# adaLN transformer block: Fourier mixing, windowed grouped-query attention, gates and feed-forward

A Trainium2 kernel in Tile, and a series of changes to it. Each change is traced through the code, then its result is given.

The kernel normalises and modulates 1152 tokens, then runs a Fourier mixer, windowed attention over four groups of nine token tiles, a gated merge and a squared-ReLU feed-forward. Most matrix products run on TensorE as three float32r products of high and low halves that `split`, `load_act` and similar code produce, with sums in PSUM banks. The adaLN columns that are needed later come from `msteps`, a list of small steps that `mod_step` pops between other work; eleven steps make one block, which accumulates in a `macc` tile, is transposed and reduced, and ends in `mods` and, for some blocks, `s2`. Each section opens its own SBUF pool (`p2`, `p1`, `p3`, `pw`), and `zpool[0]` names the pool from which steps and gate units take tiles. Tile derives all waits from the tiles' reads and writes and hands a slot on after its last accessor.

## The inputs

The reference program's inputs, by name, type and shape:

~~~text
x_prompt: float32 [1, 128, 1024]
x_sample: float32 [1, 1024, 1024]
c: float32 [1, 1024]
cache_k: float32 [1, 1, 128, 4, 64]
cache_v: float32 [1, 1, 128, 4, 64]
c_ctx: float32 [1024]
w_ada: float32 [1, 1024, 6144]
b_ada: float32 [1, 6144]
norm1_g: float32 [1, 1024]
norm2_g: float32 [1, 1024]
w_in: float32 [1, 1024, 4096]
sink: float32 [1, 16]
w_fo: float32 [1, 512, 1024]
w_ao: float32 [1, 1024, 1024]
w_out: float32 [1, 1024, 1024]
w_ff1: float32 [1, 1024, 4096]
w_ff2: float32 [1, 4096, 1024]
final_g: float32 [1024]
~~~

## The kernel

This version passes the check below. Parts that the changes do not touch are left out, as marked.

~~~python
import math
from contextlib import ExitStack
import numpy as np
import concourse.bass as bass
import concourse.tile as tile
from concourse import mybir
from concourse._compat import with_exitstack
F32 = mybir.dt.float32
F32R = mybir.dt.float32r
BF16 = mybir.dt.bfloat16
AF = mybir.ActivationFunctionType
ALU = mybir.AluOpType
PSUM = bass.MemoryType.PSUM
DRAM = bass.MemoryType.DRAM
P = 128
D = 1024
NLAT = 1024
NT = 1152
NTT = NT // P
KC = D // P
GRID_W = 64
HD = 64
HALF = HD // 2
NG = 4
QPK = 4
FW = 512
OFF_Q = FW
OFF_KV = FW + 1024
OFF_GF = OFF_KV + 512
OFF_GA = OFF_GF + 1024
DFF = 4096
EPS = 1e-6
NEG = -1e30
CH = 384
NJ = NT // CH
PIECES = ((0, 384, 0), (384, 384, 0), (768, 256, 0), (1024, 128, 1))
KT_ORDER = (0, 1, "c", 2, 3, "c", 4, 5, "c", 6, 7, "x")
KWIN = {0: (0, 3), 1: (0, 4), 2: (1, 4), 3: (3, 4), 4: (4, 4), 5: (6, 4), 6: (7, 4), 7: (8, 3), 8: (11, 1)}
FILL_F = 2
FILL_0 = 3
SKIP = 14
FILL_KV = 5
MOD_F = (3, 3, 3, 2)
NF = 6
NF2 = 4
MOD_1 = 2
MOD_2 = 1
MOD_3 = 4
MOD_W = 2
MWIN = {0: 3, 1: 1, 2: 1, 3: 1, 4: 1, 5: 1, 6: 1, 7: 0, 8: 2}
@with_exitstack
def backbone_kernel(
# ... lines 53 to 58 left out
    cache_v: bass.AP,
    w_ada: bass.AP,
    w_in: bass.AP,
    sink: bass.AP,
# ... lines 63 to 76 left out
):
    nc = tc.nc
    uid = [0]
    def nm(s):
        uid[0] += 1
        return f"{s}_{uid[0]}"
    const = ctx.enter_context(tc.tile_pool(name="const", bufs=1))
    wp = ctx.enter_context(tc.tile_pool(name="wp", bufs=1))
    bp = ctx.enter_context(tc.tile_pool(name="bp", bufs=8))
    dp = ctx.enter_context(tc.tile_pool(name="dp", bufs=1, space=DRAM))
    pmm = ctx.enter_context(tc.tile_pool(name="pmm", bufs=2, space=PSUM))
    def slot(tag, dt=F32R, pool=bp):
        return pool.tile([P, NT], dt, tag=tag, name=nm(tag))
    def mmt():
        return pmm.tile([P, 512], F32, tag="mm", name=nm("mm"))
    att_d = dp.tile([KC, P, NT], F32, name="att_d")
    f_d = dp.tile([4, P, NT], F32, name="f_d")
    z_d = dp.tile([16, P, NT], F32, name="z_d")
    kr_d = dp.tile([P, 10, NG, HD], F32, name="kr_d")
    vh_d = dp.tile([P, 10, NG, 2, HD], F32, name="vh_d")
    x1_d = dp.tile([NTT, P, D], F32, name="x1_d")
    hid_d = dp.tile([DFF // P, P, NT], F32, name="hid_d")
    ga_d = dp.tile([4, D], F32, name="ga_d")
    def sub(eng, dst, raw, hi):
        eng.tensor_tensor(dst, raw, hi.bitcast(F32), ALU.subtract)
    def split(raw, shape, lo_eng=None):
        hi = wp.tile(shape, F32R, tag="whi", name=nm("whi"), bufs=3)
        lo = wp.tile(shape, F32R, tag="wlo", name=nm("wlo"), bufs=3)
        nc.scalar.copy(hi, raw)
        sub(lo_eng or nc.vector, lo, raw, hi)
        return hi, lo
    def raw_w(shape):
        return wp.tile(shape, F32, tag="wraw", name=nm("wraw"), bufs=2)
    def load_w(src, r0, nk, c0, ncol):
        raw = raw_w([P, nk, ncol])
        nc.sync.dma_start(raw, src[r0 * P : (r0 + nk) * P, c0 : c0 + ncol].rearrange("(k p) n -> p k n", p=P))
        return split(raw, [P, nk, ncol])
    ident = const.tile([P, P], F32, name="ident")
    nc.sync.dma_start(ident, ident_in)
    ones = const.tile([P, P], F32, name="ones")
    nc.vector.memset(ones, 1.0)
    quads = const.tile([P, P], F32, name="quads")
    pairsum = const.tile([4, 2], F32, name="pairsum")
    cols = const.tile([P, 80], F32, name="cols")
    siluc = const.tile([P, 2, KC], F32, name="siluc")
    mods = const.tile([P, 48, 2], F32, name="mods")
    s1 = const.tile([P, KC, 2], F32, name="s1")
    s2 = const.tile([P, KC, 2], F32, name="s2")
    def mod(k, m, tok):
        return mods[:, k * 8 + m, tok : tok + 1]
    def rsqrt_small(dst, ssq, n):
        v = const.tile([P, n], F32, tag="rs_v", name=nm("rs_v"), bufs=2)
        a = const.tile([P, n], F32, tag="rs_a", name=nm("rs_a"), bufs=2)
        nc.vector.tensor_scalar(v, ssq, 1.0 / D, EPS, ALU.mult, ALU.add)
        nc.scalar.activation(a, v, AF.Sqrt)
        nc.vector.reciprocal(a, a)
        nc.vector.tensor_tensor(dst, a, a, ALU.mult)
        nc.vector.tensor_tensor(dst, dst, v, ALU.mult)
        nc.vector.tensor_scalar(dst, dst, -0.5, 1.5, ALU.mult, ALU.add)
        nc.vector.tensor_tensor(dst, dst, a, ALU.mult)
    def bcast_chunk(ssq3, bc, ps):
        rs = const.tile([P, 3], F32, tag="rs_r", name=nm("rs_r"), bufs=2)
        rsqrt_small(rs, ssq3, 3)
        for t in range(3):
            dg = zpool[0].tile([P, P], F32, tag="diag", name=nm("diag"), bufs=2)
            nc.vector.tensor_scalar(dg, ident, rs[:, t : t + 1], None, ALU.mult)
            nc.tensor.matmul(ps[:, t * P : (t + 1) * P], ones, dg, start=True, stop=True)
        nc.scalar.copy(bc, ps[:, :CH])
    def mm3(out, ah, al, bh, bl, start, stop):
        nc.tensor.matmul(out, ah, bh, start=start, stop=False)
        nc.tensor.matmul(out, ah, bl, start=False, stop=False)
        return nc.tensor.matmul(out, al, bh, start=False, stop=stop).ins
    def gemm_unit(ps, j, ws, xs, o=None, w=CH):
        o = j * CH if o is None else o
        r = slice(o, o + w)
        n = len(ws)
        for k in range(n):
            (wh, wl), (xh, xl) = ws[k], xs[k]
            mm3(ps[:, :w], wh, wl, xh[:, r], xl[:, r], k == 0, k == n - 1)
    def wcols(blk, nk):
        return [(blk[0][:, k, :], blk[1][:, k, :]) for k in range(nk)]
    h_hi = [slot("b0") if m < 4 else slot("b1") for m in range(KC)]
    h_lo = [slot("b0") if m < 4 else slot("b1") for m in range(KC)]
    hs = list(zip(h_hi, h_lo))
    ROUNDS = ((0, 1, 2, 3, 4, 5), (6, 7, 8))
    def tok_proj_round(tiles, c0, bank, evac, before=None):
        ps = {}
        ahead = 2
        if before is not None:
            for k in range(ahead):
                before(k)
        for k in range(KC):
            if before is not None and k + ahead < KC:
                before(k + ahead)
            if k % 2 == 0:
                wh, wl = load_w(w_in, k, 2, c0, 512)
            for t in tiles:
                if k == 0:
                    ps[t] = bank()
                r = slice(t * P, (t + 1) * P)
                a, b = h_hi[k][:, r], h_lo[k][:, r]
                kk = k % 2
                nc.tensor.matmul(ps[t], a, wh[:, kk, :], start=(k == 0), stop=False)
                nc.tensor.matmul(ps[t], a, wl[:, kk, :], start=False, stop=False)
                last = nc.tensor.matmul(ps[t], b, wh[:, kk, :], start=False, stop=(k == KC - 1))
        if evac is None:
            return ps
        for t in tiles:
            evac(t, ps[t])
        return last.ins
    zpool = [None]
    ZB = [2]
    def mod_blocks():
        for blk in range(4, 12):
            st = {}
            for k in range(11):
                def step(blk=blk, k=k, st=st):
                    if k == 0:
                        st["a"] = zpool[0].tile([P, 2, 512], F32, tag="macc", name=nm("macc"), bufs=1)
                    acc = st["a"]
                    if k < 8:
                        wa = zpool[0].tile([P, 512], F32, tag="mraw", name=nm("mraw"), bufs=3)
                        nc.sync.dma_start(wa, w_ada[k * P : (k + 1) * P, blk * 512 : (blk + 1) * 512])
                        for tok in range(2):
                            sc_ = siluc[:, tok, k : k + 1]
                            if k == 0:
                                nc.vector.tensor_scalar(acc[:, tok, :], wa, sc_, None, ALU.mult)
                            else:
                                nc.vector.scalar_tensor_tensor(
                                    acc[:, tok, :], wa, sc_, acc[:, tok, :], ALU.mult, ALU.add
                                )
                        return
                    if k == 8:
                        st["r"] = const.tile([P, 2, 16], F32, tag="red", name=nm("red"), bufs=1)
                    red = st["r"]
                    if k < 10:
                        tok = k - 8
                        tr = zpool[0].tile([P, 512], F32, tag="mraw", name=nm("mraw"), bufs=3)
                        nc.vector.transpose(tr, acc[:, tok, :])
                        nc.vector.tensor_reduce(
                            red[:, tok, :], tr.rearrange("p (c j) -> p c j", j=32), mybir.AxisListType.X, ALU.add
                        )
                        return
                    pm = mmt()
                    nc.tensor.matmul(pm[:, 0:32], quads, red.rearrange("p t c -> p (t c)"), start=True, stop=True)
                    pv = pm[:, 0:32].rearrange("p (t m q) -> p m t q", t=2, m=4)
                    for q in range(4):
                        pr = slice(32 * q, 32 * q + 32)
                        nc.vector.tensor_tensor(
                            mods[pr, blk * 4 : blk * 4 + 4, :],
                            pv[pr, :, :, q],
                            cols[pr, 16 + blk * 4 : 20 + blk * 4].unsqueeze(2).to_broadcast([32, 4, 2]),
                            ALU.add,
                        )
                    if blk in (8, 9):
                        b0 = (blk - 8) * 4
                        sv = s2[:, b0 : b0 + 4, :]
                        nc.vector.tensor_scalar(sv, mods[:, 32 + b0 : 36 + b0, :], 1.0, None, ALU.add)
                        nc.vector.tensor_tensor(
                            sv, sv, cols[:, 72 + b0 : 76 + b0].unsqueeze(2).to_broadcast([P, 4, 2]), ALU.mult
                        )
                yield step
    msteps = list(mod_blocks())
    def mod_step(n):
        for _ in range(n):
            if msteps:
                msteps.pop(0)()
    with ExitStack() as sf:
        qa = sf.enter_context(tc.tile_pool(name="qa", bufs=6, space=PSUM))
        def bank6():
            return qa.tile([P, 512], F32, tag="x", name=nm("x"))
        def evac_u(t, ps):
            nc.scalar.copy(u[:, t, :], ps)
        with ExitStack() as s0:
            p0 = s0.enter_context(tc.tile_pool(name="p0", bufs=1))
            rows_sb = p0.tile([80, P], F32, name="rows_sb")
            nc.sync.dma_start(rows_sb, rows)
            xnT = p0.tile([P, KC, NT], F32, name="xnT")
            ssq = p0.tile([P, 10], F32, name="ssq")
            rstd1 = p0.tile([P, 10], F32, name="rstd1")
            ps = mmt()
            nc.tensor.transpose(ps[:, :80], rows_sb, ident[:80, :80])
            nc.vector.tensor_copy(cols, ps[:, :80])
            nc.vector.tensor_tensor(pairsum, ident[0:4, 0:4:2], ident[0:4, 1:4:2], ALU.add)
            sl = p0.tile([P, 16], F32, name="sl")
            nc.scalar.activation(sl, cols[:, 0:16], AF.Exp, scale=-1.0)
            warm = p0.tile([P, 1], F32, name="warm")
            nc.scalar.activation(warm, sl[:, 0:1], AF.Sqrt)
            nc.vector.tensor_scalar(sl, sl, 1.0, None, ALU.add)
            nc.vector.reciprocal(sl, sl)
            nc.vector.tensor_tensor(siluc.rearrange("p t k -> p (t k)"), cols[:, 0:16], sl, ALU.mult)
            c4 = p0.tile([P, KC, 2, 2], F32R, name="c4")
            sil_kt = siluc.rearrange("p t k -> p k t")
            nc.vector.tensor_copy(c4[:, :, :, 0], sil_kt)
            sub(nc.vector, c4[:, :, :, 1], sil_kt, c4[:, :, :, 0])
            crep = p0.tile([P, KC, 32, 4], F32R, name="crep")
            for k in range(KC):
                nc.vector.tensor_copy(
                    crep[:, k], c4.bitcast(F32)[:, k].rearrange("p a b -> p (a b)").unsqueeze(1).to_broadcast([P, 32, 4])
                )
            raws = {}
            def wada_load(m):
                raws[m] = []
                for hf in range(2):
                    raw = p0.tile([P, 4, 2, P], F32, tag="wada", name=nm("wada"), bufs=4)
                    for e in range(2):
                        nc.sync.dma_start(
                            raw[:, :, e, :],
                            w_ada[hf * 512 : (hf + 1) * 512, e * D + m * P : e * D + (m + 1) * P].rearrange(
                                "(k p) n -> p k n", p=P
                            ),
                        )
                    raws[m].append(raw)
            for t0 in range(0, NTT, 3):
                xts = []
                for t in range(t0, t0 + 3):
                    xt = p0.tile([P, D], F32, tag="xt", name=nm("xt"), bufs=9)
                    nc.sync.dma_start(xt, x_lat[t * P : (t + 1) * P, :] if t < 8 else x_ctx)
                    sq = p0.tile([P, D], BF16, tag="sq", name=nm("sq"), bufs=1)
                    nc.scalar.activation(sq, xt, AF.Square, accum_out=ssq[:, t : t + 1])
                    xts.append(xt)
                rsqrt_small(rstd1[:, t0 : t0 + 3], ssq[:, t0 : t0 + 3], 3)
                for t, xt in zip(range(t0, t0 + 3), xts):
                    if t % 3 == 1:
                        nc.gpsimd.tensor_scalar(xt, xt, rstd1[:, t : t + 1], 1.0, ALU.mult, ALU.mult)
                    else:
                        nc.vector.tensor_scalar(xt, xt, rstd1[:, t : t + 1], None, ALU.mult)
                    for hh in range(2):
                        ps = bank6()
                        for m in range(4):
                            mm = hh * 4 + m
                            nc.tensor.transpose(ps[:, m * P : (m + 1) * P], xt[:, mm * P : (mm + 1) * P], ident)
                        (nc.scalar.copy if hh else nc.vector.tensor_copy)(
                            xnT[:, hh * 4 : hh * 4 + 4, t * P : (t + 1) * P], ps.rearrange("p (m t) -> p m t", m=4)
                        )
            def make_h(m):
# ... lines 313 to 340 left out
                mr = p0.tile([4, 256], F32, tag="mr", name=nm("mr"), bufs=2)
# ... lines 342 to 359 left out
        p2 = sf.enter_context(tc.tile_pool(name="p2", bufs=1))
        u = p2.tile([P, NTT, FW], F32, name="u")
# ... lines 362 to 364 left out
        def gate_units():
            for m in range(16):
                blk = []
                for j in range(NJ):
                    def emit(m=m, j=j, blk=blk):
                        if j == 0:
                            blk.append(load_w(w_in, 0, KC, OFF_GF + m * P, P))
                        ps = mmt()
                        gemm_unit(ps, j, wcols(blk[0], KC), hs)
                        z = zpool[0].tile([P, CH], F32, tag="z", name=nm("z"), bufs=ZB[0])
                        nc.scalar.copy(z, ps[:, :CH])
                        nc.sync.dma_start(z_d[m][:, j * CH : (j + 1) * CH], z)
# ... lines 377 to 384 left out
        gates = list(gate_units())
        def filler(n, after=None):
            for _ in range(n):
                if gates:
                    if after is None:
                        gates.pop(0)()
                    else:
                        with tc.issue_after(after):
                            gates.pop(0)()
        filler(FILL_0)
        NDFT = 3328
        dhi = p2.tile([P, NDFT], F32R, name="dhi")
        dlo = p2.tile([P, NDFT], F32R, name="dlo")
# ... lines 398 to 405 left out
        for gi in range(4):
            ug = u[:, :, gi * P : (gi + 1) * P]
            st = p2.tile([P, 9, P], F32, tag="st", name=nm("st"), bufs=1)
            e4 = p2.tile([P, 4, P], F32, tag="e4", name=nm("e4"), bufs=1)
            e2 = p2.tile([P, 2, P], F32, tag="e2", name=nm("e2"), bufs=1)
# ... lines 411 to 417 left out
            sth = p2.tile([P, 9, P], F32R, tag="sth", name=nm("sth"), bufs=1)
            stl = p2.tile([P, 9, P], F32R, tag="stl", name=nm("stl"), bufs=1)
# ... lines 420 to 432 left out
            pqh = p2.tile([P, 2, 512], F32R, tag="pqh", name=nm("pqh"), bufs=1)
            pql = p2.tile([P, 2, 512], F32R, tag="pql", name=nm("pql"), bufs=1)
            pxh = p2.tile([P, 258], F32R, tag="pxh", name=nm("pxh"), bufs=1)
            pxl = p2.tile([P, 258], F32R, tag="pxl", name=nm("pxl"), bufs=1)
            for src, o, n, f0, fs in ((pa, 0, 256, 1, 2), (pb, 0, 128, 2, 4), (pb, 256, 64, 4, 8), (pb, 384, 64, 0, 8)):
                sv = src[:, o : o + 2 * n].rearrange("p (a k) -> p a k", a=2)
                dh_, dl_ = pqh[:, :, f0:512:fs], pql[:, :, f0:512:fs]
                nc.scalar.copy(dh_, sv)
                sub(nc.vector, dl_, sv, dh_)
            nc.scalar.copy(pxh[:, 0:256], px[:, 0:256])
            sub(nc.vector, pxl[:, 0:256], px[:, 0:256], pxh[:, 0:256])
# ... lines 444 to 446 left out
            pc, pd, pe = bank6(), bank6(), bank6()
            mm3(pc, cc[0], cc[1], pqh[:, 0], pql[:, 0], True, True)
            mm3(pd, sc[0], sc[1], pqh[:, 1], pql[:, 1], True, True)
            mm3(pe[:, 0:128], cc[0], cc[1], pxh[:, 0:128], pxl[:, 0:128], True, False)
            mm3(pe[:, 0:128], sc[0], sc[1], pxh[:, 128:256], pxl[:, 128:256], False, True)
            mm3(pe[:, 128:130], cc[0], cc[1], pxh[:, 256:258], pxl[:, 256:258], True, True)
            sq_ = p2.tile([P, 512], F32, tag="sq_", name=nm("sq_"), bufs=1)
            nc.scalar.copy(sq_, pd)
            f = p2.tile([P, NT], F32, tag="f", name=nm("f"), bufs=1)
# ... lines 456 to 461 left out
            filler(FILL_F, anchor)
            mod_step(MOD_F[gi])
    with ExitStack() as s1x:
        p1 = s1x.enter_context(tc.tile_pool(name="p1", bufs=1))
        zpool[0] = p1
        identr = p1.tile([P, P], F32R, name="identr")
        nc.scalar.copy(identr, ident)
        mask = p1.tile([P, 6 * P], F32, name="mask")
        nc.sync.dma_start(mask, mask_in)
        rope = p1.tile([P, 2, 8, HD], F32, name="rope")
        nc.sync.dma_start(rope, rope_in)
        sink_sb = p1.tile([P, 16], F32, name="sink_sb")
        nc.sync.dma_start(sink_sb, sink)
        sink8 = p1.tile([P, 16], F32, name="sink8")
        nc.vector.tensor_scalar(sink8, sink_sb, 8.0, None, ALU.mult)
        def apply_rope(dst, src, t, hi=None):
            a = p1.tile([P, 4, HD], F32, tag="ra", name=nm("ra"), bufs=2)
            b = p1.tile([P, 4, HD], F32, tag="rb", name=nm("rb"), bufs=1)
            nc.vector.tensor_tensor(a, src, rope[:, 0, t, :].unsqueeze(1).to_broadcast([P, 4, HD]), ALU.mult)
            sw = src.rearrange("p h (d two) -> p h d two", two=2)
            sn = rope[:, 1, t, :].unsqueeze(1).to_broadcast([P, 4, HD])
            nc.vector.tensor_tensor(
                b.rearrange("p h (d two) -> p h d two", two=2),
                sw[:, :, :, ::-1],
                sn.rearrange("p h (d two) -> p h d two", two=2),
                ALU.mult,
            )
            nc.vector.tensor_tensor(dst, a, b, ALU.add)
            if hi is not None:
                nc.vector.tensor_tensor(hi, a, b, ALU.add)
        def put_v(src, t):
            vv = p1.tile([P, NG, 2, HD], F32R, tag="qhl", name=nm("qhl"), bufs=2)
            nc.scalar.copy(vv[:, :, 0, :], src)
            sub(nc.vector, vv[:, :, 1, :], src, vv[:, :, 0, :])
            nc.sync.dma_start(vh_d[:, t], vv.bitcast(F32))
        with ExitStack() as skv:
            qk = skv.enter_context(tc.tile_pool(name="qk", bufs=6, space=PSUM))
            def bankk():
                return qk.tile([P, 512], F32, tag="x", name=nm("x"))
            def evac_kv(t, ps):
# ... lines 502 to 504 left out
                kr = p1.tile([P, NG, HD], F32, tag="qr", name=nm("qr"), bufs=2)
                if t < 8:
                    apply_rope(kr, kps, t)
                else:
                    nc.scalar.copy(kr, kps)
                    nc.sync.dma_start(out_k, kr)
                    vo = p1.tile([P, NG, HD], F32, tag="ra", name=nm("ra"), bufs=2)
# ... lines 512 to 514 left out
            vc = p1.tile([P, NG, HD], F32, tag="ra", name=nm("ra"), bufs=2)
            nc.sync.dma_start(vc, cache_v)
            put_v(vc, 9)
            kc_ = p1.tile([P, NG, HD], F32, tag="qr", name=nm("qr"), bufs=2)
            nc.sync.dma_start(kc_, cache_k)
            nc.sync.dma_start(kr_d[:, 9], kc_)
            tok_proj_round(ROUNDS[0], OFF_KV, bankk, evac_kv)
            anchor = tok_proj_round(ROUNDS[1], OFF_KV, bankk, evac_kv)
            filler(FILL_KV, anchor)
        q1 = s1x.enter_context(tc.tile_pool(name="q1", bufs=1, space=PSUM))
        def load_q(g):
            out = []
            for hf in range(2):
                raw = raw_w([P, 4, 256])
                c0 = OFF_Q + g * 256
                nc.sync.dma_start(raw, w_in[hf * 512 : (hf + 1) * 512, c0 : c0 + 256].rearrange("(k p) n -> p k n", p=P))
                hi = p1.tile([P, 4, 256], F32R, tag="qwh", name=nm("qwh"), bufs=2)
                lo = p1.tile([P, 4, 256], F32R, tag="qwl", name=nm("qwl"), bufs=2)
                nc.scalar.copy(hi, raw)
                sub(nc.vector, lo, raw, hi)
                out.append((hi, lo))
            return out
        def attention_q(g, i, qw):
            psq = q1.tile([P, 512], F32, tag="q", name=nm("q"), bufs=1)
# ... lines 539 to 543 left out
            qr = p1.tile([P, 4, HD], F32, tag="qr", name=nm("qr"), bufs=2)
            qhl = p1.tile([P, 4, 2, HD], F32R, tag="qhl", name=nm("qhl"), bufs=2)
            if i < 8:
                apply_rope(qr, qsrc, i, qhl[:, :, 0, :])
            else:
                nc.scalar.copy(qr, qsrc)
                nc.scalar.copy(qhl[:, :, 0, :], qsrc)
            sub(nc.vector, qhl[:, :, 1, :], qr, qhl[:, :, 0, :])
            psT = q1.tile([P, 512], F32R, tag="ptp", name=nm("ptp"), bufs=2)
# ... lines 553 to 557 left out
            qT = p1.tile([P, 4, P], F32R, tag="qT", name=nm("qT"), bufs=2)
            nc.scalar.copy(qT.rearrange("p h t -> p (h t)"), psT)
            return qT, anchor
        def attention_scores(g, i, qT):
            k0, nb = KWIN[i]
            n = nb * P
            m0 = MWIN[i] * P
            pts = []
            for pr in range(2):
                pt = p1.tile([P, 2, 516], F32, tag="pt", name=nm("pt"), bufs=4)
                mx = p1.tile([P, 8], F32, tag="mx", name=nm("mx"), bufs=4)
                h0 = g * 4 + pr * 2
                nc.gpsimd.tensor_copy(pt[:, :, n : n + 1], sink8[:, h0 : h0 + 2].unsqueeze(2))
                for e in range(2):
                    h = pr * 2 + e
                    sp = q1.tile([P, 512], F32, tag="s", name=nm("s"), bufs=2)
                    nc.tensor.matmul(sp[:, :n], qT[:, h, :], kth[:, k0 * P : k0 * P + n], start=True, stop=False)
                    nc.tensor.matmul(sp[:, :n], qT[:, h, :], ktl[:, k0 * P : k0 * P + n], start=False, stop=True)
                    nc.vector.tensor_tensor_reduce(
                        out=pt[:, e, :n],
# ... lines 578 to 584 left out
                    )
                nc.vector.tensor_scalar(mx[:, 2:4], mx[:, 0:2], -0.125, None, ALU.mult)
                for e in range(2):
                    nc.scalar.activation(
# ... lines 589 to 596 left out
                for e in range(2):
                    nc.gpsimd.tensor_scalar(pt[:, e, :n], pt[:, e, :n], mx[:, 6 + e : 7 + e], 1.0, ALU.mult, ALU.mult)
                pts.append(pt)
            return pts
        def attention_out(g, i, pts, vg):
            k0, nb = KWIN[i]
            for pr, pt in enumerate(pts):
                po = q1.tile([P, 512], F32, tag="o", name=nm("o"), bufs=1)
                nh = (nb + 1) // 2
                for hb in range(nh):
                    bl = list(range(hb * 2, min(nb, hb * 2 + 2)))
                    pst = q1.tile([P, 2, 2, P], F32, tag="ptp", name=nm("ptp"), bufs=2)
                    for bi, b in enumerate(bl):
                        for e in range(2):
                            nc.tensor.transpose(pst[:, bi, e, :], pt[:, e, b * P : (b + 1) * P], ident)
                    ph = p1.tile([P, 2, 2 * P], F32R, tag="ph", name=nm("ph"), bufs=3)
                    pl = p1.tile([P, 2, 2 * P], F32R, tag="pl", name=nm("pl"), bufs=3)
                    w = len(bl)
                    src = pst.rearrange("p b e t -> p b (e t)")[:, :w]
                    nc.scalar.copy(ph[:, :w], src)
                    sub(nc.vector, pl[:, :w], src, ph[:, :w])
                    for bi, b in enumerate(bl):
                        kb = {"c": 9, "x": 8}.get(KT_ORDER[k0 + b], KT_ORDER[k0 + b])
                        vst = vg[:, kb].rearrange("p a d -> p (a d)")
                        nc.tensor.matmul(po[:, :256], vst, ph[:, bi, :], start=(b == 0), stop=False)
                        nc.tensor.matmul(po[:, :256], vst, pl[:, bi, :], start=False, stop=(b == nb - 1))
                ot = p1.tile([P, P], F32, tag="ot", name=nm("ot"), bufs=2)
                at = p1.tile([P, P], F32, tag="at", name=nm("at"), bufs=2)
                nc.scalar.copy(ot[0:64], po[64:128, 0:128])
                nc.scalar.copy(ot[64:128], po[0:64, 128:256])
                nc.vector.tensor_tensor(at[0:64], po[0:64, 0:128], ot[0:64], ALU.add)
                nc.vector.tensor_tensor(at[64:128], po[64:128, 128:256], ot[64:128], ALU.add)
                nc.sync.dma_start(att_d[2 * g + pr][:, i * P : (i + 1) * P], at)
        kth = p1.tile([P, 12 * P], F32R, name="kth")
        ktl = p1.tile([P, 12 * P], F32R, name="ktl")
        def load_kv(g):
            kd = p1.tile([P, 10, 2, HD], F32, tag="kd", name=nm("kd"), bufs=1)
            for e in range(2):
                nc.sync.dma_start(kd[:, :, e, :], kr_d[:, :, g, :])
            vg = p1.tile([P, 10, 2, HD], F32R, tag="vg", name=nm("vg"), bufs=2)
            nc.gpsimd.dma_start(vg, vh_d[:, :, g])
            return kd, vg
        def put_k(kd, q):
            pk = q1.tile([P, 512], F32, tag="ptp", name=nm("ptp"), bufs=2)
            for b in range(4):
                kb = {"c": 9, "x": 8}.get(KT_ORDER[q * 4 + b], KT_ORDER[q * 4 + b])
                nc.tensor.transpose(pk[:, b * P : (b + 1) * P], kd[:, kb].rearrange("p a d -> p (a d)"), ident)
            sl_ = slice(q * 512, (q + 1) * 512)
            nc.scalar.copy(kth[:, sl_], pk)
            sub(nc.vector, ktl[:, sl_], pk, kth[:, sl_])
        fx, part, wfo = [], [], []
        def load_fx():
            wfo.append(load_w(w_fo, 0, 4, 0, 2 * P))
            fx.extend((slot("b0"), slot("b0")) for m in range(4))
            for m in range(0, 4, 2):
                for j in range(NJ):
# ... lines 653 to 662 left out
        def f_unit(n):
            for _ in range(min(n, len(funits))):
                m, j = funits.pop(0)
                if m % 2 == 0 and j == 0 and m:
                    wfo[0] = load_w(w_fo, 0, 4, m * P, 2 * P)
                wh, wl = wfo[0]
# ... lines 669 to 677 left out
        nxt = attention_q(0, 0, qw)
        pending = None
        for s, (g, i) in enumerate(units):
            qT, anchor = nxt
# ... lines 682 to 687 left out
            pts = attention_scores(g, i, qT)
            if i == 0 and g:
                put_k(kv[g][0], 2)
            if g + 1 < NG:
# ... lines 692 to 694 left out
                    put_k(kv[g + 1][0], 0)
                if i == 7:
                    put_k(kv[g + 1][0], 1)
            if pending is not None:
                attention_out(*pending)
                if s % SKIP:
                    filler(1, anchor)
# ... lines 702 to 709 left out
    q3 = ctx.enter_context(tc.tile_pool(name="q3", bufs=6, space=PSUM))
    ZB[0] = 6
    def gt():
        return q3.tile([P, 512], F32, tag="x", name=nm("x"))
    fbank[0] = gt
    ms = []
    with ExitStack() as sao:
        p3 = sao.enter_context(tc.tile_pool(name="p3", bufs=1))
        ep = sao.enter_context(tc.tile_pool(name="ep", bufs=8))
        zpool[0] = p3
        def zload(src, j):
            z = p3.tile([P, CH], F32, tag="z", name=nm("z"), bufs=7)
            nc.sync.dma_start(z, src[:, j * CH : (j + 1) * CH])
            return z
        def load_act(src, hi, lo):
            for j in range(NJ):
                r = slice(j * CH, (j + 1) * CH)
                z = zload(src, j)
                nc.scalar.copy(hi[:, r], z)
                sub(nc.vector, lo[:, r], z, hi[:, r])
            return hi, lo
        att = []
        for m in range(KC):
            att.append(load_act(att_d[m], slot("e0", pool=ep), slot("e1", pool=ep)))
            f_unit(3)
            mod_step(MOD_1)
        f_unit(24)
        for m in range(KC):
            blk = load_w(w_ao, 0, KC, m * P, P)
            mh = slot("b0")
            zs = []
            for j in range(NJ):
                r = slice(j * CH, (j + 1) * CH)
                ps = gt()
                gemm_unit(ps, j, wcols(blk, KC), att)
                z = zload(z_d[8 + m], j)
                nc.scalar.activation(z, z, AF.Sigmoid)
                nc.vector.tensor_tensor(z, ps[:, :CH], z, ALU.mult)
                zf = zload(z_d[m], j)
                nc.scalar.activation(zf, zf, AF.Sigmoid)
                nc.gpsimd.tensor_tensor(zf, zf, part[m][:, r], ALU.mult)
                nc.gpsimd.tensor_tensor(z, z, zf, ALU.add)
                nc.scalar.copy(mh[:, r], z)
                zs.append(z)
                mod_step(MOD_2)
            ml = slot("b1")
            for j, z in enumerate(zs):
                r = slice(j * CH, (j + 1) * CH)
                sub(nc.vector, ml[:, r], z, mh[:, r])
            ms.append((mh, ml))
        mod_step(MOD_3)
    def ga_rows(k, row):
        for tok in range(2):
            nc.sync.dma_start(ga_d[row + tok].rearrange("(m p) -> p m", p=P), mods[:, k * 8 : k * 8 + 8, tok])
    def ga_load(pool, row, tag):
        out = []
        for tok in range(2):
            g = pool.tile([P, D], F32, tag=tag, name=nm(tag), bufs=2)
            nc.sync.dma_start(g, ga_d[row + tok].partition_broadcast(P))
            out.append(g)
        return out
    ga_rows(2, 0)
    srp = ctx.enter_context(tc.tile_pool(name="srp", bufs=1, reuse_waits="tile"))
    def stage():
        return srp.tile([P, NT], F32, tag="sr", name=nm("sr"), bufs=2)
    HB = 512
    ff1 = ExitStack()
    py = ff1.enter_context(tc.tile_pool(name="py", bufs=1, reuse_waits="tile"))
    def ytile(dt=F32):
        return py.tile([P, 4, HB], dt, tag="y", name=nm("y"), bufs=5)
    yr = [[ytile() for _ in range(2)] for _ in range(2)]
    cth = py.tile([P, KC, P], F32R, name="cth")
    ctl = py.tile([P, KC, P], F32R, name="ctl")
    with ExitStack() as swo:
        pw = swo.enter_context(tc.tile_pool(name="pw", bufs=1, reuse_waits="tile"))
        zpool[0] = pw
        ga1 = ga_load(pw, 0, "ga")
        for grp in ((0, 1, 2), (3, 4, 5), (6, 7, 8)):
            xts = {}
            for t in grp:
                xts[t] = pw.tile([P, D], F32, tag="xt", name=nm("xt"), bufs=3)
                nc.sync.dma_start(xts[t], x_lat[t * P : (t + 1) * P, :] if t < 8 else x_ctx)
            banks = {(t, h): gt() for t in grp for h in range(2)}
            def wout_mm(t, h, k, w):
                r = slice(t * P, (t + 1) * P)
                c = slice(h * HB, (h + 1) * HB)
                mh, ml = ms[k]
                wh, wl = w
                ps = banks[t, h]
                nc.tensor.matmul(ps, mh[:, r], wh[:, 0, c], start=(k == 0), stop=False)
                nc.tensor.matmul(ps, mh[:, r], wl[:, 0, c], start=False, stop=False)
                nc.tensor.matmul(ps, ml[:, r], wh[:, 0, c], start=False, stop=(k == KC - 1))
# ... lines 802 to 811 left out
            for t in grp:
                tok = 0 if t < 8 else 1
                xt = xts[t]
                sq2 = const.tile([P, 4], F32, tag="sq2", name=nm("sq2"), bufs=3)
                for h in range(2):
# ... lines 817 to 819 left out
                    tmp = pw.tile([P, HB], F32, tag="tmp", name=nm("tmp"), bufs=2)
# ... lines 821 to 825 left out
                rs = const.tile([P, 1], F32, tag="rs3", name=nm("rs3"), bufs=3)
                rsqrt_small(rs, sq2[:, 2:3], 1)
                hn = pw.tile([P, D], F32, tag="hn", name=nm("hn"), bufs=2)
                nc.scalar.activation(hn[:, :HB], xt[:, :HB], AF.Copy, scale=rs)
                nc.vector.tensor_scalar(hn[:, HB:], xt[:, HB:], rs, None, ALU.mult)
                if t == 8:
                    craw = pw.tile([P, KC, P], F32, tag="xt", name=nm("xt"), bufs=3)
# ... lines 833 to 852 left out
    pf = ff1.enter_context(tc.tile_pool(name="pf", bufs=1, reuse_waits="tile"))
    def unit_bp():
        hs_ = [slot("b0")[:, : 2 * HB].rearrange("p (a n) -> p a n", a=2) for _ in range(2)]
        ls_ = [slot("b1")[:, : 2 * HB].rearrange("p (a n) -> p a n", a=2) for _ in range(2)]
        return hs_, ls_
    def unit_pf():
        hs_ = [pf.tile([P, 2, HB], F32R, tag="xu", name=nm("xu"), bufs=4) for _ in range(2)]
        ls_ = [pf.tile([P, 2, HB], F32R, tag="xu", name=nm("xu"), bufs=4) for _ in range(2)]
        return hs_, ls_
    def unit_y():
        h_, l_ = ytile(F32R), ytile(F32R)
        return [h_[:, 0:2], h_[:, 2:4]], [l_[:, 0:2], l_[:, 2:4]]
    def t_split(raw, units):
        hs_, ls_ = units
        for e in range(2):
            rv = raw[:, 2 * e : 2 * e + 2]
            nc.scalar.copy(hs_[e], rv)
            sub(nc.vector, ls_[e], rv, hs_[e])
        return [(hs_[k // 2][:, k % 2], ls_[k // 2][:, k % 2]) for k in range(4)]
    (y11, y12), (y21, y22) = yr
    T = {}
    raws = {}
    wu = {}
    def ff1_load(p):
        raws[p] = []
        for kh in range(2):
            raw = raw_w([P, 4, 256])
            nc.sync.dma_start(
                raw, w_ff1[kh * 512 : (kh + 1) * 512, p * 256 : (p + 1) * 256].rearrange("(k p) n -> p k n", p=P)
            )
            raws[p].append(raw)
    def ff1_ab(p):
        r0, r1 = raws[p]
        wu[p] = {"u1": split(r0, [P, 4, 256]), "u2": split(r1, [P, 4, 256])}
    def ff1_sums(p):
        r0, r1 = raws.pop(p)
        sa = stage()[:, : 2 * HB].rearrange("p (a k n) -> p a k n", a=2, k=4)
        sb = stage()[:, : 2 * HB].rearrange("p (a k n) -> p a k n", a=2, k=4)
        a11, a21, a12, a22 = r0[:, :, 0:P], r0[:, :, P:], r1[:, :, 0:P], r1[:, :, P:]
        nc.gpsimd.tensor_tensor(sa[:, 0], a21, a22, ALU.add)
        nc.gpsimd.tensor_tensor(sa[:, 1], sa[:, 0], a11, ALU.subtract)
        nc.gpsimd.tensor_tensor(sb[:, 0], a11, a21, ALU.subtract)
        nc.gpsimd.tensor_tensor(sb[:, 1], a12, sa[:, 1], ALU.subtract)
        return sa, sb
    def ff1_c(p, sums):
        sa, sb = sums
        u3 = split(sa.rearrange("p a k n -> p (a k n)"), [P, 2 * HB])
        h4 = pf.tile([P, 2 * HB], F32R, tag="w4h", name=nm("w4h"))
        l4 = pf.tile([P, 2 * HB], F32R, tag="w4l", name=nm("w4l"))
# ... lines 902 to 907 left out
    def wsel(p, i):
        u = wu[p]
        if i in (1, 2, 4):
            h_, l_ = u["u1"] if i == 1 else u["u2"]
            c = slice(P, 2 * P) if i == 4 else slice(0, P)
            return [(h_[:, k, c], l_[:, k, c]) for k in range(4)]
        h_, l_ = u["u3"] if i in (5, 6) else u["u4"]
        e = {5: 0, 6: 1, 7: 0, 3: 1}[i]
        return [(h_[:, e, k], l_[:, e, k]) for k in range(4)]
    def prod(ps, p, i, cont=False):
        for k, ((wh, wl), (xh, xl)) in enumerate(zip(wsel(p, i), T[i])):
            nc.tensor.matmul(ps, wh, xh, start=(k == 0 and not cont), stop=False, skip_group_check=cont)
            nc.tensor.matmul(ps, wh, xl, start=False, stop=False, skip_group_check=cont)
            nc.tensor.matmul(ps, wl, xh, start=False, stop=(k == 3), skip_group_check=cont)
    def otile(n=HB):
        return pf.tile([P, HB], F32, tag="o", name=nm("o"), bufs=9)[:, :n]
    def hid_out(v, f, half):
        nc.gpsimd.tensor_tensor(v, v, v, ALU.mult)
        nc.sync.dma_start(hid_d[f][:, half * HB : (half + 1) * HB], v)
    st = {}
    def step_p1(p):
        st[p] = {"a": gt()}
        prod(st[p]["a"], p, 1)
        st[p]["p1"] = otile()
        nc.scalar.copy(st[p]["p1"], st[p]["a"])
    def step_p2(p):
        a = st[p]["a"]
        prod(a, p, 2, cont=True)
        v = otile()
        nc.scalar.activation(v, a, AF.Relu)
        hid_out(v, 2 * p, 0)
    def step_p4(p):
        st[p]["e"] = gt()
        prod(st[p]["e"], p, 4)
# ... lines 942 to 954 left out
    def step_ctx2(p):
        v = st[p]["ctx"]
        pt = mmt()
        for e in range(2):
            nc.tensor.transpose(pt[:, e * P : (e + 1) * P], v[:, e * P : (e + 1) * P], ident)
        vo = otile(256)
        nc.scalar.copy(vo, pt[:, :256])
        for e in range(2):
            nc.sync.dma_start(hid_d[2 * p + e][:, 2 * HB :], vo[:, e * P : (e + 1) * P])
    def step_p6(p):
        b = gt()
        prod(b, p, 6)
        u2 = otile()
        nc.vector.tensor_tensor(u2, b, st[p]["p1"], ALU.add)
        st[p]["u2"] = u2
    def relu_out(v, f, half):
        nc.scalar.activation(v, v, AF.Relu)
        hid_out(v, f, half)
    def step_p7(p):
        c = gt()
        prod(c, p, 7)
        u3 = otile()
        nc.vector.tensor_tensor(u3, c, st[p]["u2"], ALU.add)
        v = otile()
        nc.vector.tensor_tensor(v, st[p]["e"], u3, ALU.add)
        relu_out(v, 2 * p + 1, 0)
        st[p]["u3"] = u3
    def step_p5(p):
        d = gt()
        prod(d, p, 5)
        u3 = st[p]["u3"]
        nc.vector.tensor_tensor(u3, d, u3, ALU.add)
        relu_out(u3, 2 * p + 1, 1)
        st[p]["d"] = d
    def step_p3(p):
        d = st[p]["d"]
        prod(d, p, 3, cont=True)
        u2 = st[p]["u2"]
        nc.vector.tensor_tensor(u2, d, u2, ALU.add)
        relu_out(u2, 2 * p, 1)
        del st[p], wu[p]
    NP = DFF // 256
    hid, w2s = {}, {}
    p2x = [None]
    def ff2_hid(c):
        raw = stage()
        nc.sync.dma_start(raw, hid_d[c])
        hi, lo = slot("b0"), slot("b1")
        nc.scalar.copy(hi, raw)
        sub(nc.vector, lo, raw, hi)
        hid[c] = (hi, lo)
    def ff2_w(c):
# ... lines 1007 to 1012 left out
        wh = p2x[0].tile([P, D], F32R, tag="w2h", name=nm("w2h"), bufs=3)
        wl = p2x[0].tile([P, D], F32R, tag="w2l", name=nm("w2l"), bufs=3)
# ... lines 1015 to 1058 left out
    p2x[0] = ctx.enter_context(tc.tile_pool(name="p2x", bufs=1, reuse_waits="tile"))
    px2 = p2x[0]
    acc = [px2.tile([P, D], F32, name=nm("acc")) for _ in range(NTT)]
# ... lines 1062 to 1066 left out
    fg = px2.tile([P, D], F32, name="fg")
    nc.sync.dma_start(fg, final_g)
    def ff2_mm(t, h, grp):
        ps = gt()
        r = slice(t * P, (t + 1) * P)
        c = slice(h * HB, (h + 1) * HB)
        for i, f in enumerate(grp):
            (xh, xl), (wh, wl) = hid[f], w2s[f]
            nc.tensor.matmul(ps, xh[:, r], wh[:, c], start=(i == 0), stop=False)
            nc.tensor.matmul(ps, xh[:, r], wl[:, c], start=False, stop=False)
            nc.tensor.matmul(ps, xl[:, r], wh[:, c], start=False, stop=(i == len(grp) - 1))
        return ps
    for gi, grp in enumerate(groups[:-1]):
        todo = list(groups[gi + 1])
        for t in range(NTT):
# ... lines 1082 to 1092 left out
            if gi == len(groups) - 2:
                tok = 0 if t < 8 else 1
                xt = px2.tile([P, D], F32, tag="xr", name=nm("xr"), bufs=2)
# ... lines 1096 to 1098 left out
    for t in range(NTT):
        tok = 0 if t < 8 else 1
        sq2 = const.tile([P, 4], F32, tag="sq2", name=nm("sq2"), bufs=3)
        for h in range(2):
            ps = ff2_mm(t, h, groups[-1])
            c = slice(h * HB, (h + 1) * HB)
            tmp = px2.tile([P, D], F32, tag="xr", name=nm("xr"), bufs=2)[:, :HB]
# ... lines 1106 to 1109 left out
        rs = const.tile([P, 1], F32, tag="rs3", name=nm("rs3"), bufs=3)
        rsqrt_small(rs, sq2[:, 2:3], 1)
        dst = y_lat[t * P : (t + 1) * P, :] if t < 8 else y_ctx
        for h in range(2):
            c = slice(h * HB, (h + 1) * HB)
            yo = px2.tile([P, HB], F32, tag="yo", name=nm("yo"), bufs=4)
# ... lines 1116 to 1140 left out
    def dft(ns, ks):
        a = 2 * np.pi * ((np.arange(ns)[:, None] * np.asarray(ks)[None, :]) % 1024) / 1024
        return np.cos(a) * nrm, np.sin(a) * nrm
# ... lines 1144 to 1156 left out
def kernel(**inputs):
# ... lines 1158 to 1194 left out
    for name, arr in ins.items():
        arr = np.ascontiguousarray(arr)
        arrays[f"in_{name}_dram"] = arr
        args.append(nc.dram_tensor(f"in_{name}_dram", arr.shape, mybir.dt.from_np(arr.dtype), kind="ExternalInput").ap())
    for name, shape in outs:
        args.append(nc.dram_tensor(f"{name}_dram", shape, F32, kind="ExternalOutput").ap())
# ... lines 1201 to 1211 left out
~~~

## The check

Each version is built for the chip and then run in the instruction-level simulator with its race detector on. The run must end, and the outputs must be finite and agree with the reference within bounds. A version can fail by a data race (a PSUM bank conflict among them), a semaphore race, a deadlock, NaN or inf, wrong values, a read of memory that it has not written, or a refusal by the build. The simulator fills memory that was never written with NaN and refuses most reads of bytes that still belong to an earlier tile. Tile gives a tile its slot at its first write; tiles of one tag take their slots in the order in which the code first writes them, while other ready work may be reordered; a deadlock over slots is found when the kernel is built.

## Change 1, to the kernel above

~~~diff
--- before.py
+++ after.py
@@ -40,7 +40,7 @@
 FILL_0 = 3
 SKIP = 14
 FILL_KV = 5
-MOD_F = (3, 3, 3, 2)
+MOD_F = (6, 5, 6, 5)
 NF = 6
 NF2 = 4
 MOD_1 = 2
@@ -186,20 +186,28 @@
         return last.ins
     zpool = [None]
     ZB = [2]
+    MB = 256
+    mod_split = [False]
     def mod_blocks():
-        for blk in range(4, 12):
+        nb = MB // P
+        for blk in range(2 * D // MB, 6 * D // MB):
             st = {}
             for k in range(11):
                 def step(blk=blk, k=k, st=st):
                     if k == 0:
-                        st["a"] = zpool[0].tile([P, 2, 512], F32, tag="macc", name=nm("macc"), bufs=1)
+                        st["a"] = zpool[0].tile([P, 2, MB], F32, tag="macc", name=nm("macc"), bufs=1)
                     acc = st["a"]
                     if k < 8:
-                        wa = zpool[0].tile([P, 512], F32, tag="mraw", name=nm("mraw"), bufs=3)
-                        nc.sync.dma_start(wa, w_ada[k * P : (k + 1) * P, blk * 512 : (blk + 1) * 512])
+                        wa = zpool[0].tile([P, MB], F32, tag="mraw", name=nm("mraw"), bufs=2)
+                        nc.sync.dma_start(wa, w_ada[k * P : (k + 1) * P, blk * MB : (blk + 1) * MB])
                         for tok in range(2):
                             sc_ = siluc[:, tok, k : k + 1]
-                            if k == 0:
+                            if tok and mod_split[0]:
+                                dst = acc[:, tok, :] if k == 0 else wa
+                                nc.gpsimd.tensor_scalar(dst, wa, sc_, 1.0, ALU.mult, ALU.mult)
+                                if k:
+                                    nc.gpsimd.tensor_tensor(acc[:, tok, :], acc[:, tok, :], wa, ALU.add)
+                            elif k == 0:
                                 nc.vector.tensor_scalar(acc[:, tok, :], wa, sc_, None, ALU.mult)
                             else:
                                 nc.vector.scalar_tensor_tensor(
@@ -207,33 +215,34 @@
                                 )
                         return
                     if k == 8:
-                        st["r"] = const.tile([P, 2, 16], F32, tag="red", name=nm("red"), bufs=1)
+                        st["r"] = const.tile([P, 2, MB // 32], F32, tag="red", name=nm("red"), bufs=1)
                     red = st["r"]
                     if k < 10:
                         tok = k - 8
-                        tr = zpool[0].tile([P, 512], F32, tag="mraw", name=nm("mraw"), bufs=3)
+                        tr = zpool[0].tile([P, MB], F32, tag="mraw", name=nm("mraw"), bufs=2)
                         nc.vector.transpose(tr, acc[:, tok, :])
                         nc.vector.tensor_reduce(
                             red[:, tok, :], tr.rearrange("p (c j) -> p c j", j=32), mybir.AxisListType.X, ALU.add
                         )
                         return
                     pm = mmt()
-                    nc.tensor.matmul(pm[:, 0:32], quads, red.rearrange("p t c -> p (t c)"), start=True, stop=True)
-                    pv = pm[:, 0:32].rearrange("p (t m q) -> p m t q", t=2, m=4)
+                    n = 2 * MB // 32
+                    nc.tensor.matmul(pm[:, 0:n], quads, red.rearrange("p t c -> p (t c)"), start=True, stop=True)
+                    pv = pm[:, 0:n].rearrange("p (t m q) -> p m t q", t=2, m=nb)
                     for q in range(4):
                         pr = slice(32 * q, 32 * q + 32)
                         nc.vector.tensor_tensor(
-                            mods[pr, blk * 4 : blk * 4 + 4, :],
+                            mods[pr, blk * nb : blk * nb + nb, :],
                             pv[pr, :, :, q],
-                            cols[pr, 16 + blk * 4 : 20 + blk * 4].unsqueeze(2).to_broadcast([32, 4, 2]),
+                            cols[pr, 16 + blk * nb : 16 + blk * nb + nb].unsqueeze(2).to_broadcast([32, nb, 2]),
                             ALU.add,
                         )
-                    if blk in (8, 9):
-                        b0 = (blk - 8) * 4
-                        sv = s2[:, b0 : b0 + 4, :]
-                        nc.vector.tensor_scalar(sv, mods[:, 32 + b0 : 36 + b0, :], 1.0, None, ALU.add)
+                    b0 = blk * nb - 32
+                    if 0 <= b0 < 8:
+                        sv = s2[:, b0 : b0 + nb, :]
+                        nc.vector.tensor_scalar(sv, mods[:, 32 + b0 : 32 + b0 + nb, :], 1.0, None, ALU.add)
                         nc.vector.tensor_tensor(
-                            sv, sv, cols[:, 72 + b0 : 76 + b0].unsqueeze(2).to_broadcast([P, 4, 2]), ALU.mult
+                            sv, sv, cols[:, 72 + b0 : 72 + b0 + nb].unsqueeze(2).to_broadcast([P, nb, 2]), ALU.mult
                         )
                 yield step
     msteps = list(mod_blocks())
@@ -695,6 +704,8 @@
                     put_k(kv[g + 1][0], 0)
                 if i == 7:
                     put_k(kv[g + 1][0], 1)
+            mod_split[0] = True
+            mod_step(4)
             if pending is not None:
                 attention_out(*pending)
                 if s % SKIP:
~~~

The adaLN column blocks are halved to `MB = 256` with two `mraw` slots, `MOD_F` rises to 22 steps, and four steps run per attention unit with token 1's products on GpSimd. Two things are to be checked: whether every block's `macc` is begun and consumed while the pool that `zpool[0]` named at its start is open, and whether the re-indexed `mods` and `s2` slices cover the same columns.

`range(2 * D // MB, 6 * D // MB)` gives blocks 8 to 23, 16 blocks of 11 steps, 176 in all. `MOD_F` takes 22 in `p2`, two whole blocks. Attention has 4 × 9 = 36 units, so `mod_step(4)` takes 144 in `p1`, and 166 = 15 × 11 + 1. Block 23 runs `k == 0` in the last unit, with its `macc` from `p1`; its other ten steps come in the `att` loop, with `mraw` from `p3`.

`blk * nb` walks `mods` columns 16 to 47 in pairs and `b0` takes 0, 2, 4 and 6, so the slices cover the old columns.

`p3` and `ep` take the SBUF that `p1` gave up, so their tiles wait for `p1`'s release. That `macc` is released only after `nc.vector.transpose(tr, acc[:, tok, :])`, whose `tr` is a `p3` tile: a circle. `att` stays unwritten and no `w_ao` matmul starts. Blocks `m` = 0 to 2 hold the three `whi` slots, the raw tiles of `m` = 3 and 4 hold both `wraw` slots, and nothing moves.

Verdict: it deadlocks.

Result: the version deadlocked.

~~~text
DeadlockException: Deadlock detected!
Tile whi_1997_9969 (needed by I-9971, InstTensorCopy from kernel.py::105) is waiting for a slot of tag 'whi' of pool 'wp' (bufs=3); all of that tag's slots are held by whi_1955_9621, whi_1969_9737, whi_1983_9853.
Tile wraw_2024_10199 (needed by I-10200, InstDMACopy from kernel.py::112) is waiting for a slot of tag 'wraw' of pool 'wp' (bufs=2); all of that tag's slots are held by wraw_1996_9967, wraw_2010_10083.
If the tiles on a line above must be live at the same time, raise bufs= for their tag or give some of them another tag.
  line 1212, in kernel: with tile.TileContext(nc, schedule_with_timeline_sim=True) as tc:
~~~

## Change 2, to the kernel above

~~~diff
--- before.py
+++ after.py
@@ -40,7 +40,7 @@
 FILL_0 = 3
 SKIP = 14
 FILL_KV = 5
-MOD_F = (3, 3, 3, 2)
+MOD_F = (6, 5, 6, 5)
 NF = 6
 NF2 = 4
 MOD_1 = 2
@@ -186,20 +186,28 @@
         return last.ins
     zpool = [None]
     ZB = [2]
+    MB = 256
+    mod_split = [False]
     def mod_blocks():
-        for blk in range(4, 12):
+        nb = MB // P
+        for blk in range(2 * D // MB, 6 * D // MB):
             st = {}
             for k in range(11):
                 def step(blk=blk, k=k, st=st):
                     if k == 0:
-                        st["a"] = zpool[0].tile([P, 2, 512], F32, tag="macc", name=nm("macc"), bufs=1)
+                        st["a"] = zpool[0].tile([P, 2, MB], F32, tag="macc", name=nm("macc"), bufs=1)
                     acc = st["a"]
                     if k < 8:
-                        wa = zpool[0].tile([P, 512], F32, tag="mraw", name=nm("mraw"), bufs=3)
-                        nc.sync.dma_start(wa, w_ada[k * P : (k + 1) * P, blk * 512 : (blk + 1) * 512])
+                        wa = zpool[0].tile([P, MB], F32, tag="mraw", name=nm("mraw"), bufs=2)
+                        nc.sync.dma_start(wa, w_ada[k * P : (k + 1) * P, blk * MB : (blk + 1) * MB])
                         for tok in range(2):
                             sc_ = siluc[:, tok, k : k + 1]
-                            if k == 0:
+                            if tok and mod_split[0]:
+                                dst = acc[:, tok, :] if k == 0 else wa
+                                nc.gpsimd.tensor_scalar(dst, wa, sc_, 1.0, ALU.mult, ALU.mult)
+                                if k:
+                                    nc.gpsimd.tensor_tensor(acc[:, tok, :], acc[:, tok, :], wa, ALU.add)
+                            elif k == 0:
                                 nc.vector.tensor_scalar(acc[:, tok, :], wa, sc_, None, ALU.mult)
                             else:
                                 nc.vector.scalar_tensor_tensor(
@@ -207,33 +215,34 @@
                                 )
                         return
                     if k == 8:
-                        st["r"] = const.tile([P, 2, 16], F32, tag="red", name=nm("red"), bufs=1)
+                        st["r"] = const.tile([P, 2, MB // 32], F32, tag="red", name=nm("red"), bufs=1)
                     red = st["r"]
                     if k < 10:
                         tok = k - 8
-                        tr = zpool[0].tile([P, 512], F32, tag="mraw", name=nm("mraw"), bufs=3)
+                        tr = zpool[0].tile([P, MB], F32, tag="mraw", name=nm("mraw"), bufs=2)
                         nc.vector.transpose(tr, acc[:, tok, :])
                         nc.vector.tensor_reduce(
                             red[:, tok, :], tr.rearrange("p (c j) -> p c j", j=32), mybir.AxisListType.X, ALU.add
                         )
                         return
                     pm = mmt()
-                    nc.tensor.matmul(pm[:, 0:32], quads, red.rearrange("p t c -> p (t c)"), start=True, stop=True)
-                    pv = pm[:, 0:32].rearrange("p (t m q) -> p m t q", t=2, m=4)
+                    n = 2 * MB // 32
+                    nc.tensor.matmul(pm[:, 0:n], quads, red.rearrange("p t c -> p (t c)"), start=True, stop=True)
+                    pv = pm[:, 0:n].rearrange("p (t m q) -> p m t q", t=2, m=nb)
                     for q in range(4):
                         pr = slice(32 * q, 32 * q + 32)
                         nc.vector.tensor_tensor(
-                            mods[pr, blk * 4 : blk * 4 + 4, :],
+                            mods[pr, blk * nb : blk * nb + nb, :],
                             pv[pr, :, :, q],
-                            cols[pr, 16 + blk * 4 : 20 + blk * 4].unsqueeze(2).to_broadcast([32, 4, 2]),
+                            cols[pr, 16 + blk * nb : 16 + blk * nb + nb].unsqueeze(2).to_broadcast([32, nb, 2]),
                             ALU.add,
                         )
-                    if blk in (8, 9):
-                        b0 = (blk - 8) * 4
-                        sv = s2[:, b0 : b0 + 4, :]
-                        nc.vector.tensor_scalar(sv, mods[:, 32 + b0 : 36 + b0, :], 1.0, None, ALU.add)
+                    b0 = blk * nb - 32
+                    if 0 <= b0 < 8:
+                        sv = s2[:, b0 : b0 + nb, :]
+                        nc.vector.tensor_scalar(sv, mods[:, 32 + b0 : 32 + b0 + nb, :], 1.0, None, ALU.add)
                         nc.vector.tensor_tensor(
-                            sv, sv, cols[:, 72 + b0 : 76 + b0].unsqueeze(2).to_broadcast([P, 4, 2]), ALU.mult
+                            sv, sv, cols[:, 72 + b0 : 72 + b0 + nb].unsqueeze(2).to_broadcast([P, nb, 2]), ALU.mult
                         )
                 yield step
     msteps = list(mod_blocks())
@@ -521,6 +530,7 @@
             tok_proj_round(ROUNDS[0], OFF_KV, bankk, evac_kv)
             anchor = tok_proj_round(ROUNDS[1], OFF_KV, bankk, evac_kv)
             filler(FILL_KV, anchor)
+            mod_step(22)
         q1 = s1x.enter_context(tc.tile_pool(name="q1", bufs=1, space=PSUM))
         def load_q(g):
             out = []
@@ -695,6 +705,8 @@
                     put_k(kv[g + 1][0], 0)
                 if i == 7:
                     put_k(kv[g + 1][0], 1)
+            mod_split[0] = True
+            mod_step(4)
             if pending is not None:
                 attention_out(*pending)
                 if s % SKIP:
~~~

The adaLN blocks shrink to 256 columns, with 22 steps under `MOD_F`, 22 more after the key/value projection, and four per attention unit with token 1 on GpSimd. Two things are to be checked: whether the in-place GpSimd products in `wa` and sums into `acc` match the Vector path for token 1, and whether no block's `macc` is still in use when `p2` or `p1` closes.

Once `mod_split[0]` is set, token 1's `dst` is `acc[:, tok, :]` at `k == 0` and `wa` afterwards. GpSimd multiplies by `sc_` and by 1.0, then, for `k` above 0, adds `wa` into `acc[:, tok, :]`, which is the product and sum that `scalar_tensor_tensor` forms. Token 0's Vector read of `wa` comes first in the code, and Tile makes the overwriting GpSimd product wait for it. The next user of that `mraw` slot waits for the last GpSimd instruction that reads `wa`. The two tokens use separate halves of `acc`, so the paths agree.

There are 16 blocks of 11 steps, 176 in all. `MOD_F` sums to 22, so blocks 8 and 9 begin and end in `p2`. `mod_step(22)` stands after `zpool[0] = p1` and runs blocks 10 and 11. The remaining 132 steps are 33 × 4, and attention has 4 × 9 = 36 units, so block 23 ends in the 33rd unit with `p1` still open. Every later call finds `msteps` empty. No `macc` crosses a pool, and all of `mods` 16 to 47 and `s2` is written.

Verdict: it passes the check.

Result: the version passed the check.

## Change 3, on top of change 2

~~~diff
--- before.py
+++ after.py
@@ -40,7 +40,7 @@
 FILL_0 = 3
 SKIP = 14
 FILL_KV = 5
-MOD_F = (6, 5, 6, 5)
+MOD_F = (3, 3, 3, 2)
 NF = 6
 NF2 = 4
 MOD_1 = 2
~~~

`MOD_F` goes back to `(3, 3, 3, 2)`, so 11 modulation steps instead of 22 run in the Fourier section and the later calls take up the rest. Two things are to be checked: whether the 11 steps end on a block boundary before `p2` closes, and whether the steps left in `msteps` run out, or stop between blocks, before `p1` closes.

The four Fourier passes call `mod_step(MOD_F[gi])` with 3, 3, 3 and 2, which are the 11 steps `k` = 0 to 10 of block 8. The last reader of its `macc` is the transpose at `k` = 9, and the step at `k` = 10 reads `red` and not `macc`. Both run in the `gi` loop, inside `p2`, so the stop is a block boundary and `p2` closes with no `macc` pending.

Of 176 steps, 165 remain, and `zpool[0] = p1` precedes all of them. `mod_step(22)` runs blocks 9 and 10, leaving 143, or 13 blocks. Attention has 4 × 9 = 36 units with room for 144: 35 units take 140, and the last pops `k` = 8, 9 and 10 of block 23. Its fourth pop does nothing because of `if msteps:`. The `mod_split` switch falls after 33 steps, between blocks. Every `macc` begun in `p1` is therefore consumed before `p1` closes, and `mods` and `s2` are complete before `ga_rows(2, 0)`.

Verdict: it passes the check.

Result: the version passed the check.
